# A change to a kernel

A Trainium2 kernel in raw Bass. Each change is traced through the code before it is run; then its result is given, and at the end why.

## The inputs

From the reference program:

~~~python
D_MODEL = 2048
BATCH = 1
SEQ = 256
DEPTH = 1
CHUNK = 64
D_MIX = D_MODEL
D_CONV = D_MIX // 2
D_MLSTM = D_MIX - D_CONV
CONV_K = 3
M_HEADS = 8
M_HEAD_DIM = D_MLSTM // M_HEADS
D_IN = 3 * D_CONV + 4 * D_MLSTM + 2 * M_HEADS
PEER_HEADS = 8
N_KEYS = 128
N_EXPERTS = N_KEYS * N_KEYS
PEER_TOPK = 16
PEER_QDIM = 256
PEER_HALF = PEER_QDIM // 2
PEER_BLOCK = 128
ALPHA = (2 * DEPTH) ** 0.25
BETA = (8 * DEPTH) ** -0.25
LN_EPS = 1e-5
Q_BLOCK = 128
D_MIX_2 = D_MODEL
HGRN_WIDTH = D_MIX_2 // 2
HGRN_DK = 128
HGRN_HEADS = HGRN_WIDTH // HGRN_DK
HGRN_DV = HGRN_WIDTH // HGRN_HEADS
FOX_WIDTH = D_MIX_2 - HGRN_WIDTH
FOX_HEAD_DIM = 128
FOX_HEADS = FOX_WIDTH // FOX_HEAD_DIM
D_FF = ((8 * D_MODEL // 3 + 255) // 256) * 256
CONV_WIDTH = 3
EPS = 1e-6
FOX_GATE_BIAS_OFFSET = 2.0
IN_SIZES = (HGRN_HEADS * HGRN_DK, HGRN_HEADS * HGRN_DK, HGRN_WIDTH, HGRN_WIDTH,
            FOX_WIDTH, FOX_WIDTH, FOX_WIDTH, FOX_HEADS)
D_IN_2 = sum(IN_SIZES)
def setup_inputs(seed=0):
    out = dict(first_inputs(seed))
    for name, value in second_inputs(seed + 1).items():
        if name != "x":
            out[name + "_2"] = value
    return out
def setup_inputs(seed=0):
    import zlib
    import numpy as np
    out = dict(_drawn_inputs(seed))
    spreads = {}
    factors = {'ln_in_b': 2.806,
     'conv_b': 8.0,
     'mh_norm_g': 4.107,
     'ln1_b': 3.117,
     'ln2_b': 3.267,
     'norm1_gain_2': 2.834,
     'hgrn_norm_gain_2': 7.79,
     'fox_gate_bias_2': 3.011,
     'norm2_gain_2': 11.127,
     'ffn_conv_b_2': 31.701,
     'final_norm_gain_2': 21.442}
    for name, (base, spread) in spreads.items():
        noise = np.random.default_rng([zlib.crc32(name.encode()), seed]).standard_normal(out[name].shape)
        drawn = base * np.exp(spread * noise) if base else spread * noise
        out[name] = __import__('jax').numpy.asarray(drawn.astype(out[name].dtype))
    for name, factor in factors.items():
        out[name] = (out[name] * factor).astype(out[name].dtype)
    return out
~~~

## The kernel

This version passes the check below. Parts that the changes do not touch are left out, as marked.

~~~python
from contextlib import ExitStack
import concourse.bass as bass
from concourse import mybir
F32 = mybir.dt.float32
F32R = mybir.dt.float32r
I32 = mybir.dt.int32
U32 = mybir.dt.uint32
ALU = mybir.AluOpType
ACT = mybir.ActivationFunctionType
AX = mybir.AxisListType.X
ds = bass.ds
P = 128
T = 256
TB = T // P
D = 2048
DC = D // P
W = 512
UC = 4
UNITS = DC // UC
# ... lines 20 to 40 left out
S_IN, S_OUT, S_WQ, S_IN2, S_OUT2, S_FF, S_DOWN = 0, 14, 18, 22, 36, 40, 62
# ... lines 42 to 48 left out
        self.eng, self.sem, self.passed, self.n, self.reg, self.per = eng, sem, passed, 0, None, 0
# ... lines 50 to 60 left out
        self.reg, self.per, self.at = reg, per, self.n
# ... lines 62 to 67 left out
def block_kernel(nc, inp, out):
    ctx = ExitStack()
    with ctx:
        build(nc, inp, out, ctx)
def build(nc, inp, out, ctx):
    def sem(name):
# ... lines 74 to 79 stand in the diff
        small_in = sem("small_in")
        wf_in = sem("wf_in")
        keys_in = sem("keys_in")
        stored = sem("stored")
# ... lines 84 to 93 left out
        tm_ready = sem("tm_ready")
        xt_ps = sem("xt_ps")
        xt_hi = sem("xt_hi")
        xt_lo = sem("xt_lo")
# ... lines 98 to 102 left out
        mix_lo = sem("mix_lo")
# ... lines 104 to 186 left out
    def at(name, kb, shape, dt=F32):
        return nc.alloc_sbuf_tensor_at(name, [P, *shape], dt, offset=base + int(kb * K))
    raw = [at(f"raw{k}", 8 * k, [UC, W]) for k in range(UNITS)]
    wh = [at(f"wh{k}", 32 + 8 * k, [UC, W], F32R) for k in range(2)]
    wl = [at(f"wl{k}", 48 + 8 * k, [UC, W], F32R) for k in range(2)]
    XHL = at("XHL", 64, [DC, 2, T], F32R)
    XH, XL = XHL[:, :, 0, :], XHL[:, :, 1, :]
    RES = at("RES", 96, [TB, D])
    MIX = at("MIX", 112, [DC, T])
    GAIN = at("GAIN", 112, [D])
    BIAS = at("BIAS", 120, [D])
    ident = at("ident", 128, [P])
# ... lines 199 to 207 left out
    SM = 137.25
    bgate = at("bgate", SM, [1])
    fbias = at("fbias", SM + 0.0625, [1])
    hgain = at("hgain", SM + 0.125, [DH])
# ... lines 212 to 217 stand in the diff
    lbs = at("lbs", SM + 1.34375, [H])
    lb = at("lb", SM + 1.375, [H])
    omlb = at("omlb", SM + 1.40625, [H])
    dcay = at("dcay", SM + 1.4375, [H, NCH])
# ... lines 222 to 227 stand in the diff
    mhg = at("mhg", PH + 40.5, [HW])
    wg_raw = at("wg_raw", PH + 44.5, [DC, 16])
    wg_h = at("wg_h", PH + 45.5, [DC, 16], F32R)
    wg_l = at("wg_l", PH + 46.5, [DC, 16], F32R)
# ... lines 232 to 315 left out
    PS = ctx.enter_context(nc.psum_tensor("PS", [P, 8, 512], F32))
    raw_full = [sem(f"raw_full{k}") for k in range(UNITS)]
# ... lines 318 to 322 left out
    x_in = [sem(f"x_in{tb}") for tb in range(TB)]
# ... lines 324 to 331 left out
    def split_hi(act, s, u):
        act.wait_ge(raw_full[u], (s + 1) * 16)
        if not (isinstance(s, int) and s == 0 and u < 2):
            act.wait_ge(w_free[u % 2], s * 2 + u // 2)
        act.copy(wh[u % 2][:], raw[u][:]).then_inc(hi_full[u % 2], 1)
    def split_lo(dve, s, u):
        dve.wait_ge(hi_full[u % 2], s * 2 + u // 2 + 1)
        dve.tensor_tensor(wl[u % 2][:], raw[u][:], wh[u % 2][:].bitcast(F32),
                          ALU.subtract).then_inc(lo_full[u % 2], 1)
    def slab_ready(eng, s):
        eng.wait_ge(w_free[1], s * 2 + 2)
    def lead(eng, split, s0):
        split(eng, s0, 0)
        split(eng, s0, 1)
# ... lines 346 to 371 left out
    def pe_wide_slab(pe, half, buf, x_in=None):
        pe.wait_ge(evac[buf], half)
        o, low = wide_out(buf), low_out(buf)
        for u in range(UNITS):
            k = u % 2
            pe.wait_ge(lo_full[k], half * 4 + buf * 2 + u // 2 + 1)
            if x_in:
                pe.wait_ge(x_in[0], x_in[1] + u)
            for t in range(4):
                for c in range(UC):
                    x = slice(t * P, t * P + P)
                    d = u * UC + c
                    pe.matmul(o[:, t, :], wh[k][:, c, x], XHL[:, d, :, :].rearrange("p a n -> p (a n)"),
                              start=d == 0, stop=False, skip_group_check=True)
                    m = pe.matmul(low[:, t, :], wl[k][:, c, x], XH[:, d, :], start=False,
                                  stop=d == DC - 1, skip_group_check=True)
            m.then_inc(w_free[k], 1)
    def pe_slab(pe, half, buf, cm, events=None, slab=None, x_in=None):
        if not (isinstance(half, int) and half == 0):
            pe.wait_ge(evac[buf], half)
# ... lines 392 to 398 stand in the diff
    def mm_unit(pe, u, buf, cm):
        k = u % 2
        if cm:
            o = cm_out(buf)
            for t in range(4):
                for c in range(UC):
                    x = slice(t * P, t * P + P)
                    d = u * UC + c
                    first = u == 0 and c == 0 and t % 2 == 0
                    pe.matmul(o[:, t, :], wh[k][:, c, x], XH[:, d, :], start=first, stop=False,
                              skip_group_check=True)
                    pe.matmul(o[:, t, :], wh[k][:, c, x], XL[:, d, :], start=False, stop=False,
                              skip_group_check=True)
                    m = pe.matmul(o[:, t, :], wl[k][:, c, x], XH[:, d, :], start=False,
                                  stop=d == DC - 1, skip_group_check=True)
            return m
        o = tm_out(buf)
        for tb in range(TB):
            y = slice(tb * P, tb * P + P)
            for c in range(UC):
                d = u * UC + c
                pe.matmul(o[:, tb, :], XH[:, d, y], wh[k][:, c, :], start=d == 0, stop=False,
                          skip_group_check=True)
                pe.matmul(o[:, tb, :], XH[:, d, y], wl[k][:, c, :], start=False, stop=False,
                          skip_group_check=True)
                m = pe.matmul(o[:, tb, :], XL[:, d, y], wh[k][:, c, :], start=False,
                              stop=d == DC - 1, skip_group_check=True)
        return m
    def bank4(b):
# ... lines 428 to 439 stand in the diff
        for g in range(g0, g1):
            act.wait_ge(S.xt_ps, 8 * n + g + 1)
            act.copy(x_part(XH, g), bank4(g)).then_inc(S.xt_hi, 1)
    def x_lo(dve, n, g0=0, g1=8):
        for g in range(g0, g1):
            dve.wait_ge(S.xt_hi, 8 * n + g + 1)
            dve.tensor_tensor(x_part(XL, g), bank4(g), x_part(XH, g).bitcast(F32),
                              ALU.subtract).then_inc(S.xt_lo, 1)
    def mix_hi(act, g):
        act.copy(XH[:, 4 * g:4 * g + 4, :], MIX[:, 4 * g:4 * g + 4, :]).then_inc(S.mix_hi, 1)
    def mix_lo(dve, n, g):
        dve.wait_ge(S.mix_hi, 4 * n + g + 1)
        dve.tensor_tensor(XL[:, 4 * g:4 * g + 4, :], MIX[:, 4 * g:4 * g + 4, :],
                          XH[:, 4 * g:4 * g + 4, :].bitcast(F32), ALU.subtract).then_inc(S.mix_lo, 1)
# ... lines 454 to 457 left out
    def _(sp):
        def row(v, n):
            return v.partition_broadcast(P)
        def load_x(tb):
            sp.dma_start(RES[:, tb, :], inp["x"][0].rearrange("(b p) d -> b p d", p=P)[tb]).then_inc(x_in[tb], 16)
# ... lines 463 to 474 stand in the diff
        sp.dma_start(stage[32:48, 0, :], inp["hgrn_lb_param_2"].rearrange("l (c p) -> (l c) p", p=P)).then_inc(S.stage_in, 16)
        fw = inp["ffn_conv_w_2"][0].rearrange("j (c p) -> j c p", p=P)
        sp.dma_start(stage[0:FC, 1, :], fw[0]).then_inc(S.stage_in, 16)
        sp.dma_start(stage[FC:2 * FC, 1, :], fw[1]).then_inc(S.stage_in, 16)
        sp.dma_start(stage[0:FC, 2, :], fw[2]).then_inc(S.stage_in, 16)
        sp.dma_start(stage[FC:2 * FC, 2, :], inp["ffn_conv_b_2"][0].rearrange("(c p) -> c p", p=P)).then_inc(S.stage_in, 16)
        sp.dma_start(bgate[0:16, :], inp["b_gate"].rearrange("o p -> p o")).then_inc(S.small_in, 16)
        sp.dma_start(fbias[0:H, :], inp["fox_gate_bias_2"].rearrange("o p -> p o")).then_inc(S.small_in, 16)
        sp.dma_start(hgain[:], row(inp["hgrn_norm_gain_2"][0], DH)).then_inc(S.small_in, 16)
        sp.dma_start(mhg[:], row(inp["mh_norm_g"][0], HW)).then_inc(S.small_in, 16)
        sp.dma_start(wg_raw[:], w_in[:, :, 14 * W:14 * W + 16]).then_inc(S.small_in, 16)
        def stream(s0, w, c0, n):
            with sp.Fori(0, n) as i:
                for u in range(UNITS):
                    load_unit(sp, i + s0, u, w[:, u * UC:(u + 1) * UC, ds(i * W + c0, W)])
        stream(1, w_in, 7 * W, 5)
        stream(6, w_in, 2 * W, 4)
        stream(10, w_in, 0, 2)
        stream(12, w_in, 12 * W, 2)
        stream(S_OUT, w_view(inp["w_out"]), 0, 2)
        sp.wait_ge(S.mix_lo, 4)
        sp.dma_start(GAIN[:], row(inp["ln1_g"][0], D)).then_inc(S.norm_in, 16)
        sp.dma_start(BIAS[:], row(inp["ln1_b"][0], D)).then_inc(S.norm_in, 16)
        keys = inp["peer_keys"][0].rearrange("h q n c -> (h q) n c")
        for n in range(2 * H):
            sp.dma_start(KR[:, n, :], keys[n]).then_inc(S.keys_in, 16)
        stream(S_OUT + 2, w_view(inp["w_out"]), 2 * W, 2)
        stream(S_WQ, w_view(inp["peer_wq"]), 0, 4)
        sp.wait_ge(S.scores_cp, 8)
        sp.dma_start(GAIN[:], row(inp["ln2_g"][0], D)).then_inc(S.norm_in, 16)
        sp.dma_start(BIAS[:], row(inp["ln2_b"][0], D)).then_inc(S.norm_in, 16)
        sp.wait_ge(w_free[1], 2 * S_IN2)
        sp.dma_start(GAIN3[:], row(inp["norm1_gain_2"][0], D)).then_inc(S.norm_in, 16)
        sp.wait_ge(last_full[1], 16 * (TOPK // RING))
        w_in2 = w_view(inp["w_in_2"])
        for u in range(UNITS):
            load_unit(sp, S_IN2, u, w_in2[:, u * UC:(u + 1) * UC, 2 * W:3 * W])
        sp.wait_ge(S.ffsum, 8)
        sp.dma_start(wf_raw[:], w_in2[:, :, 14 * W:14 * W + H]).then_inc(S.wf_in, 16)
        with sp.Fori(0, 1) as i:
            for u in range(UNITS):
                load_unit(sp, i + S_IN2 + 1, u, w_in2[:, u * UC:(u + 1) * UC, ds(i * W + 3 * W, W)])
        stream(S_IN2 + 2, w_in2, 0, 2)
        stream(S_IN2 + 4, w_in2, 4 * W, 2)
        stream(S_IN2 + 6, w_in2, 8 * W, 6)
        stream(S_IN2 + 12, w_in2, 6 * W, 2)
        w_out2 = w_view(inp["w_out_2"])
        def load_out(j):
            for u in range(UNITS):
                r = (u + UNITS // 2) % UNITS * UC
                load_unit(sp, S_OUT2 + j, u, w_out2[:, r:r + UC, j * W:(j + 1) * W])
        load_out(0)
        load_out(1)
        sp.wait_ge(S.mix_lo, 8)
        sp.dma_start(GAIN[:], row(inp["norm2_gain_2"][0], D)).then_inc(S.norm_in, 16)
        load_out(2)
        load_out(3)
        wgt, wup = w_view(inp["w_ffn_gate_2"]), w_view(inp["w_ffn_up_2"])
        with sp.Fori(0, FPAIRS) as i:
            for k, w in enumerate((wgt, wup)):
                for u in range(UNITS):
                    load_unit(sp, i * 2 + S_FF + k, u, w[:, u * UC:(u + 1) * UC, ds(i * W, W)])
        wdn = inp["w_ffn_down_2"][0].rearrange("(c p) (b n) -> c p b n", p=P, n=W)
# ... lines 538 to 544 stand in the diff
            sp.dma_start(out[0].rearrange("(b p) d -> b p d", p=P)[tb], RES[:, tb, :]).then_inc(S.stored, 16)
        sp.wait_ge(S.stored, 16 * TB)
    @block.gpsimd
    def _(pool):
        link = Chain(pool, S.pool_chain, S.pool_passed)
        pool.memset(stage[:], 0.0).then_inc(S.stage_clear, 1)
        link(pool.memset(ident[:], 0.0))
        pool.affine_select(ident[:], ident[:], [[1, P]], ALU.not_equal, 1.0, base=0,
# ... lines 553 to 574 left out
        def v_row(s, tb, k, first):
            if first and k == 0:
                pool.wait_ge(w_free[1], 2 * S_WQ + 8)
            if not (first and k < RING):
                wait_alone(pool, S.v_done, s * TOPK + k - RING + 1, S.pool_passed)
            gather(vb[k % RING], vidx[:, tb, :], k, inp["peer_v"][0], v_full[k % RING])
        def step(s, tb, first=False):
# ... lines 582 to 591 left out
        for k in range(TOPK):
# ... lines 593 to 598 left out
            gather(ub[k % RING], vidx[:, LAST % 2, :], k, inp["peer_v"][0], last_full[k % RING])
    @block.scalar
    def _(act):
        link = Chain(act, S.act_chain, S.act_passed)
# ... lines 603 to 613 stand in the diff
        def q_out(dst, scale):
            def f(s):
                slab_ready(act, s)
                act.activation(dst[:, 4 * (s % 2):4 * (s % 2) + 4, :], cm_out(s % 2), ACT.Copy,
                               scale=scale).then_inc(evac[s % 2], 1)
            return f
        def v_out(s):
            slab_ready(act, s)
            act.copy(VX[:, :, 4 * (s % 2):4 * (s % 2) + 4, 0:DH],
                     tm_out(s % 2).rearrange("p b (h d) -> p b h d", d=DH)).then_inc(evac[s % 2], 1)
        def o_out(s):
            slab_ready(act, s)
            act.activation(OG[:, :, W * (s % 2):W * (s % 2) + W], tm_out(s % 2),
                           ACT.Sigmoid).then_inc(evac[s % 2], 1)
        def gate_log(n, x):
            act.wait_ge(S.gate_abs, n + 1)
            link(act.activation(x, x, ACT.Exp, scale=-1.0))
            act.activation(x, x, ACT.Ln, bias=1.0).then_inc(S.gate_ln, 1)
# ... lines 632 to 667 left out
        def keys_turned():
            for n in range(4):
                act.wait_ge(S.keyT_ps, n + 1)
                act.copy(KX[:, 4 * n:4 * n + 4, :],
# ... lines 672 to 676 left out
        run_slabs(act, split_hi, S_OUT, 4, plan([(1, 2, bound_exp), (3, 2, keys_turned)]), True)
        split_hi(act, S_WQ, 1)
        root(4, rstd[:])
        x_hi(act, 1)
        def pq_out(s):
            slab_ready(act, s)
            j = s - S_WQ
            act.copy(PQ[:, 4 * j:4 * j + 4, :], cm_out(s % 2)).then_inc(evac[s % 2], 1)
        def scores_out(q):
            for tb in range(TB):
                n = TB * q + tb
                act.wait_ge(S.score_ps, n + 1)
                act.copy(SC[:, tb, 2 * q:2 * q + 2, :, :],
                         PS[:, 4 + n % 4, :].rearrange("p (h c k) -> p h c k", h=2, c=2)).then_inc(S.scores_cp, 1)
# ... lines 691 to 697 stand in the diff
            [(1, 2, lambda: soft(0, 0))]))
        scores_out(3)
        def weigh(n, tb, first=False, rows=range(TOPK)):
# ... lines 701 to 703 left out
            for k in rows:
                if not first:
                    act.wait_ge(S.v_done, (n - 1) * TOPK + k + 1)
                act.activation(diag[:, k, :], ident[:], ACT.Copy, scale=ew[:, tb, k:k + 1]).then_inc(S.diag_ready, 1)
# ... lines 708 to 718 left out
        root(5, rstd[:, 0:1])
        root(6, rstd[:, 0:1])
        x_hi(act, 2, 0, 4)
        split_hi(act, S_IN2, 0)
        root(7, rstd[:, 1:2])
# ... lines 724 to 726 left out
        def wf_split():
            act.wait_ge(S.wf_in, 16)
            act.copy(wf_h[:], wf_raw[:]).then_inc(S.wf_hi, 1)
# ... lines 730 to 744 left out
        def gq_out(s):
            slab_ready(act, s)
            j = s % 2
            act.activation(part(G_Q, j), cm_out(j), ACT.Copy, scale=SCALE).then_inc(evac[j], 1)
            act.wait_ge(S.ke_arg, j + 1)
            act.activation(part(G_E, j), part(G_E, j), ACT.Exp).then_inc(S.expe_ready, 1)
        def nb_exp(j):
            act.wait_ge(S.q_decayed, j + 1)
            act.activation(part(G_K, j), part(G_B, j), ACT.Exp, scale=-1.0).then_inc(S.expnb_ready, 1)
        def fqk_out(dst, scale):
            def f(s):
                slab_ready(act, s)
                act.wait_ge(S.k_decayed, 2)
                act.activation(part(dst, s % 2), cm_out(s % 2), ACT.Copy, scale=scale).then_inc(evac[s % 2], 1)
            return f
        def tm_copy(dst):
            def f(s):
                slab_ready(act, s)
                act.copy(dst[:, :, W * (s % 2):W * (s % 2) + W], tm_out(s % 2)).then_inc(evac[s % 2], 1)
# ... lines 764 to 769 left out
        def g_step(n):
            if n < H:
# ... lines 772 to 776 left out
                act.copy(KE[CHUNK:P, 1, :], kt[CHUNK:P, 0, :]).then_inc(S.g_ke, 1)
            if n >= 2:
                act.wait_ge(S.g_o, n - 1)
                act.copy(GO[:, n - 2, :, :], PS[:, 7, 0:T].rearrange("p (b d) -> p b d", b=TB)).then_inc(S.g_ocp, 1)
        def a_step(n):
            if 2 <= n < H + 2:
# ... lines 783 to 786 left out
                act.copy(PM2[:, g % 2, :], PS[:, 5, 0:384]).then_inc(S.a_pTcp, 1)
# ... lines 788 to 822 left out
        def gate_copy(n, s):
            slab_ready(act, s)
            act.copy(FG[:], high_out(0)).then_inc(S.ff_gate, 1)
        def up_copy(n, s):
            slab_ready(act, s)
            act.copy(FU[:], high_out(1)).then_inc(S.ff_value, 1)
# ... lines 829 to 848 left out
        def down_hi(j, s, u0=0, u1=UNITS):
            for u in range(u0, u1):
                split_hi(act, s, u)
                act.copy(ah[u % 2][:], FA[:, ds(j * UNITS + u, 1), :].rearrange("p o n -> p (o n)")
                         if not isinstance(j, int) else FA[:, j * UNITS + u, :]).then_inc(S.ah_full, 1)
# ... lines 854 to 860 left out
        for tb in range(TB):
            act.wait_ge(S.summed, tb + 1)
            act.activation(NRM[:, tb, :], RES[:, tb, :], ACT.Square, accum_out=msq[:, tb:tb + 1]).then_inc(S.squares, 1)
            root(12 + tb, rstd[:, tb:tb + 1])
    @block.vector
    def _(dve):
        link = Chain(dve, S.dve_chain, S.dve_passed)
        def inverse_root(n, x, src, eps):
            dve.tensor_scalar(x, src, eps, None, ALU.add).then_inc(S.square_ready, 1)
# ... lines 870 to 877 left out
        def layer_norm(n, norms_in, ready):
            moments()
            inverse_root(n, rstd[:], mv[:, :, 1], LN_EPS)
            dve.wait_ge(S.norm_in, norms_in)
            for tb in range(TB):
                link(dve.scalar_tensor_tensor(RES[:, tb, :], RES[:, tb, :], mv[:, tb, 0:1], GAIN[:],
                                              ALU.subtract, ALU.mult))
                link(dve.scalar_tensor_tensor(RES[:, tb, :], RES[:, tb, :], rstd[:, tb:tb + 1], BIAS[:],
                                              ALU.mult, ALU.add), ready)
        def rms_norm(n, dst, norms_in, ready):
            moments()
            link(dve.tensor_tensor(msq[:], mv[:, :, 0], mv[:, :, 0], ALU.mult))
            link(dve.tensor_tensor(msq[:], msq[:], mv[:, :, 1], ALU.add))
            inverse_root(n, rstd[:], msq[:], RMS_EPS)
            dve.wait_ge(S.norm_in, norms_in)
            for tb in range(TB):
                dve.scalar_tensor_tensor(dst[:, tb, :], RES[:, tb, :], rstd[:, tb:tb + 1], GAIN[:],
                                         ALU.mult, ALU.mult).then_inc(ready, 1)
        def x_lead(n, s0):
            x_lo(dve, n, 0, 5)
            split_lo(dve, s0, 1)
            x_lo(dve, n, 5, 8)
        for tb in range(TB):
            dve.wait_ge(x_in[tb], 16)
            for q in range(4):
                a = row_stats(tb, q)
# ... lines 904 to 918 stand in the diff
        def h_out(s):
            slab_ready(dve, s)
            j = s % 2
            z = ZC[:, 4 * j:4 * j + 4, :]
            link(dve.tensor_tensor(z[:, :, 2:], z[:, :, 2:], cm_out(j), ALU.mult), evac[j])
            for t in range(4 * j, 4 * j + 4):
                dve.tensor_scalar(MIX[:, t, :], ZC[:, t, 2:], cols[:, 0, 16 + t:17 + t], cols[:, 0, 24 + t:25 + t],
                                  ALU.mult, ALU.add)
            for tap in (1, 0):
                link(dve.engine_nop())
                for t in range(4 * j, 4 * j + 4):
                    dve.scalar_tensor_tensor(MIX[:, t, :], ZC[:, t, tap:tap + T],
                                             cols[:, 0, 8 * tap + t:8 * tap + t + 1], MIX[:, t, :],
                                             ALU.mult, ALU.add)
# ... lines 933 to 944 left out
        def wg_split():
            dve.wait_ge(S.wg_hi, 1)
            dve.tensor_tensor(wg_l[:], wg_raw[:], wg_h[:].bitcast(F32), ALU.subtract).then_inc(S.wg_lo, 1)
# ... lines 948 to 1002 left out
        def m_norm(tb):
            hh = HN[:, tb, :, 0:DH]
            for h in range(H):
                a = dve.tensor_scalar(HN[:, tb, h, 0:DH], HN[:, tb, h, 0:DH], hmv[:, h, 0:1], hr[:, h:h + 1],
                                      ALU.subtract, ALU.mult)
            link(a)
            link(dve.tensor_tensor(hh, hh, mhg[:].rearrange("p (h d) -> p h d", d=DH), ALU.mult))
        def m_gate(half):
            dve.wait_ge(evac[half], 7)
            for tb in range(TB):
                hh = HN[:, tb, 4 * half:4 * half + 4, 0:DH]
                og = OG[:, tb, half * W:(half + 1) * W].rearrange("p (h d) -> p h d", d=DH)
                a = dve.tensor_tensor(hh, hh, og, ALU.mult)
            link(a, S.m_y)
# ... lines 1017 to 1022 stand in the diff
            [(10, 1, lambda: m_stats(0)), (10, 2, lambda: m_norm(0)), (11, 1, lambda: m_stats(1)), (11, 2, lambda: m_norm(1)),
             (13, 1, lambda: m_gate(0))]))
        split_lo(dve, S_OUT, 0)
        mix_lo(dve, 0, 0)
        split_lo(dve, S_OUT, 1)
        m_gate(1)
        mix_lo(dve, 0, 1)
        mix_lo(dve, 0, 2)
        mix_lo(dve, 0, 3)
        def res_add(scale):
            def f(s):
                slab_ready(dve, s)
                q = s - (S_OUT if s < S_OUT2 else S_OUT2)
                r = RES[:, :, q * W:(q + 1) * W]
                link(dve.scalar_tensor_tensor(r, r, scale, tm_out(s % 2), ALU.mult, ALU.add), evac[s % 2])
# ... lines 1038 to 1043 left out
        def bound_arg():
            link(dve.tensor_tensor(lbm[:], cols[:, 0, 32:40], cols[:, 0, 40:48], ALU.max))
            dve.tensor_tensor(lb0[:], cols[:, 0, 32:40], lbm[:], ALU.subtract)
            link(dve.tensor_tensor(lb1[:], cols[:, 0, 40:48], lbm[:], ALU.subtract), S.lb_arg)
# ... lines 1048 to 1099 left out
        def dot_rows(n, tb, k0=0, k1=TOPK):
            for k in range(k0, k1):
                dve.wait_ge(u_full[k % RING], (n * (TOPK // RING) + k // RING + 1) * 16)
                dve.tensor_tensor_reduce(ub[k % RING][:], ub[k % RING][:], RES[:, tb, :], 1.0, 0.0, ALU.mult,
                                         ALU.add, dots[:, tb, k:k + 1]).then_inc(S.dot_done, 1)
# ... lines 1105 to 1189 left out
        def add_sums(tb, scale):
            for b in range(4):
                r = RES[:, tb, b * W:(b + 1) * W]
                dve.scalar_tensor_tensor(r, r, scale, PS[:, 4 * tb + b, :], ALU.mult, ALU.add).then_inc(S.ffsum, 1)
            dve.wait_ge(S.ffsum, 4 * tb + 4)
        def second_norms(tb):
# ... lines 1196 to 1201 left out
            dve.wait_ge(S.norm_in, 96)
            link(dve.scalar_tensor_tensor(RES[:, tb, :], RES[:, tb, :], mv[:, tb, 0:1], GAIN[:],
                                          ALU.subtract, ALU.mult))
            link(dve.scalar_tensor_tensor(RES[:, tb, :], RES[:, tb, :], r1, BIAS[:], ALU.mult, ALU.add))
# ... lines 1206 to 1208 left out
            link(dve.bn_aggr(mv[:, tb, :], stats[:, tb, :, :]))
            m1 = msq[:, tb:tb + 1]
            link(dve.tensor_tensor(m1, mv[:, tb, 0:1], mv[:, tb, 0:1], ALU.mult))
            link(dve.tensor_tensor(m1, m1, mv[:, tb, 1:2], ALU.add))
            inverse_root(6 + 2 * tb, r1, m1, RMS_EPS)
            dve.scalar_tensor_tensor(NRM[:, tb, :], RES[:, tb, :], r1, GAIN3[:], ALU.mult,
                                     ALU.mult).then_inc(S.tm_ready, 1)
        link(dve.tensor_scalar(RES[:, 1, :], RES[:, 1, :], ALPHA, None, ALU.mult))
# ... lines 1217 to 1224 left out
        dve.wait_ge(S.acc_done, 1)
        add_sums(1, 1.0)
        last_row(DVE_ROWS[-1])
# ... lines 1228 to 1234 stand in the diff
        dve.engine_nop().then_inc(S.nrm_used, 1)
        def wf_split():
            dve.wait_ge(S.wf_hi, 1)
            dve.tensor_tensor(wf_l[:], wf_raw[:], wf_h[:].bitcast(F32), ALU.subtract).then_inc(S.wf_lo, 1)
# ... lines 1239 to 1243 left out
        def f_fix(j):
            dve.wait_ge(evac[j], S_IN2 // 2 + 1)
            for h in range(4 * j, 4 * j + 4):
                a = dve.tensor_scalar(G_F[:, h, :], G_F[:, h, :], omlb[:, h:h + 1], lb[:, h:h + 1], ALU.mult, ALU.add)
            link(a, S.f_ready)
        def f_cumulate(j):
            dve.wait_ge(S.lnf_ready, j + 1)
            for h in range(4 * j, 4 * j + 4):
                a = dve.tensor_tensor_scan(G_B[:, h, :], smask[:], G_E[:, h, :], 0.0, ALU.mult, ALU.add)
            link(a, S.b_ready)
        def q_fix(j):
            hs = slice(4 * j, 4 * j + 4)
# ... lines 1256 to 1259 left out
            link(dve.tensor_tensor(ec, bcast(last, [4 * NCH, CHUNK]), bc, ALU.subtract), S.ke_arg)
# ... lines 1261 to 1309 left out
        def g_gate(half):
            dve.wait_ge(evac[half], S_OUT2 // 2)
# ... lines 1312 to 1400 left out
        def down_lo(j, s, u0=0, u1=UNITS):
            for u in range(u0, u1):
                split_lo(dve, s, u)
                dve.wait_ge(S.ah_full, j * UNITS + u + 1)
                dve.tensor_tensor(al[u % 2][:], FA[:, ds(j * UNITS + u, 1), :].rearrange("p o n -> p (o n)")
                                  if not isinstance(j, int) else FA[:, j * UNITS + u, :],
                                  ah[u % 2][:].bitcast(F32), ALU.subtract).then_inc(S.al_full, 1)
# ... lines 1408 to 1412 left out
        for tb in range(TB):
            dve.wait_ge(S.down_done, tb + 1)
            for b in range(4):
                r = RES[:, tb, b * W:(b + 1) * W]
                a = dve.tensor_tensor(r, r, PS[:, 4 * tb + b, :], ALU.add)
            link(a, S.summed)
        dve.wait_ge(S.norm_in, 128)
        for tb in range(TB):
            r1 = rstd[:, tb:tb + 1]
            dve.wait_ge(S.squares, tb + 1)
            link(dve.tensor_scalar(msq[:, tb:tb + 1], msq[:, tb:tb + 1], 1.0 / D, None, ALU.mult))
            inverse_root(12 + tb, r1, msq[:, tb:tb + 1], RMS_EPS)
            dve.scalar_tensor_tensor(RES[:, tb, :], RES[:, tb, :], r1, GAIN[:], ALU.mult, ALU.mult).then_inc(S.final, 1)
# ... lines 1426 to 1432 stand in the diff
            for a in range(3):
                m = pe.transpose(PS[:, 7, a * P:a * P + P], stage[:, a, :], ident[:])
            m.then_inc(S.cols_ps, 1)
        def gate_logits(width, h, l, ready):
            pe.wait_ge(ready, 1)
            o = PS[0:width, 6, 0:T]
            for d in range(DC):
                pe.matmul(o, h[:, d, :], XH[:, d, :], start=d == 0, stop=False)
                pe.matmul(o, l[:, d, :], XH[:, d, :], start=False, stop=False)
                m = pe.matmul(o, h[:, d, :], XL[:, d, :], start=False, stop=d == DC - 1)
            m.then_inc(S.gate_ps, 1)
        def forgets_down():
            pe.wait_ge(S.gates_ready, 1)
            pe.wait_ge(S.cols_ready, 1)
            pe.matmul(PS[0:H, 7, 0:T], ident[0:16, H:16], LS1[0:16, :], start=True, stop=True).then_inc(S.gates_low, 1)
        def gates_return(n, src):
            pe.wait_ge(S.gates_cm, n + 1)
            for tb in range(TB):
                m = pe.transpose(PS[:, 6, tb * P:tb * P + P], src[:, tb * P:tb * P + P], ident[:])
# ... lines 1452 to 1475 left out
        def turn_heads(half, src, y, turned, mix):
# ... lines 1477 to 1479 left out
            for tb in range(TB):
                for k in range(4):
                    m = pe.transpose(PS[:, 6 + tb, k * P:k * P + P], src(tb, 4 * half + k), ident[:])
# ... lines 1483 to 1489 left out
        def turn_keys():
            pe.wait_ge(S.keys_in, 16 * 2 * H)
            pe.wait_ge(S.mix_y, 2)
            for n in range(4):
                for k in range(4):
                    m = pe.transpose(PS[:, 4 + n, k * P:k * P + P], KR[:, 4 * n + k, :], ident[:])
                m.then_inc(S.keyT_ps, 1)
        m_events = plan(
            [(1, 1, turn_columns)],
            [(*slot(GATES1), lambda: gate_logits(16, wg_h, wg_l, S.wg_lo)), (*slot(GATES1 + 1), forgets_down),
             (*slot(GATES1 + 2), lambda: gates_return(0, BP1))],
# ... lines 1501 to 1510 stand in the diff
            pe.wait_ge(evac[q % 2], (S_WQ + q) // 2 + 1)
            for tb in range(TB):
                n = TB * q + tb
                if n >= 4:
                    pe.wait_ge(S.scores_cp, n - 3)
                for k in range(4):
                    m = pe.matmul(PS[:, 4 + n % 4, k * P:k * P + P], PQ[:, 4 * q + k, tb * P:tb * P + P],
                                  KX[:, 4 * q + k, :], start=True, stop=True)
# ... lines 1519 to 1525 stand in the diff
            for k in range(TOPK):
                pe.wait_ge(v_full[k % RING], (n * (TOPK // RING) + k // RING + 1) * 16)
                pe.wait_ge(S.diag_ready, n * TOPK + k + 1)
                for b in range(4):
                    m = pe.matmul(PS[:, 4 * tb + b, :], diag[:, k, :], vb[k % RING][:, b * W:(b + 1) * W],
# ... lines 1531 to 1538 left out
        for j, k in enumerate(PE_ROWS):
            if j == 6:
                turn_x(pe, 2, NRM, (0,))
            pe.wait_ge(last_full[k % RING], (k // RING + 1) * 16)
            pe.wait_ge(S.diag_ready, LAST * TOPK + j + 1)
            for b in range(4):
                m = pe.matmul(PS[:, 4 + b, :], diag[:, k, :], ub[k % RING][:, b * W:(b + 1) * W],
# ... lines 1546 to 1549 left out
        turn_x(pe, 2, NRM, (1,))
# ... lines 1551 to 1594 left out
        def a_step(n):
# ... lines 1596 to 1603 left out
            if n < H:
# ... lines 1605 to 1609 left out
                for tb, (a, b) in enumerate(((0, P), (P, 384))):
                    y = slice(tb * P, tb * P + P)
                    pe.matmul(PS[:, 4, a:b], FQ[:, n, y], FK[:, n, 0:b - a], start=True, stop=False)
                    m = pe.matmul(PS[:, 4, a:b], bcast(ident[:, n:n + 1], [P]), RA2[:, 0:b - a], start=False, stop=True)
                m.then_inc(S.a_scores, 1)
            if n >= 3:
# ... lines 1616 to 1621 left out
                v = slice(g * DH, (g + 1) * DH)
# ... lines 1623 to 1625 left out
        in2_events = plan(
            [(*slot(GATES2), lambda: gate_logits(H, wf_h, wf_l, S.wf_lo)),
             (*slot(GATES2 + 2), lambda: gates_return(1, BP2))],
            [(*slot(HEADS2 + n), lambda n=n: g_step(n)) for n in range(H + 2)],
            [(*divmod(ATTN + n, UNITS), lambda n=n: a_step(n)) for n in range(H + 3)],
            [(13, 2, lambda: g_turn(0))])
# ... lines 1632 to 1641 stand in the diff
        pe_wide_slab(pe, S_FF // 2, 1)
        with pe.Fori(1, FPAIRS) as i:
            for k in range(2):
                pe_wide_slab(pe, i + S_FF // 2, k)
        def down(j, s, first=False, last=False):
            for u in range(UNITS):
                k = u % 2
                pe.wait_ge(lo_full[k], s * 2 + u // 2 + 1)
                pe.wait_ge(S.al_full, j * UNITS + u + 1)
                for tb in range(TB):
                    y = slice(tb * P, tb * P + P)
                    if first and u == 0:
                        pe.wait_ge(evac[tb], S_DOWN // 2)
                    for b in range(4):
                        o = PS[:, 4 * tb + b, :]
                        for n, (x, w) in enumerate(((ah, wh), (ah, wl), (al, wh))):
                            m = pe.matmul(o, x[k][:, y], w[k][:, b, :], start=first and u == 0 and n == 0,
                                          stop=last and u == UNITS - 1 and n == 2, skip_group_check=True)
                    if last and u == UNITS - 1:
                        m.then_inc(S.down_done, 1)
                if not (last and u == UNITS - 1):
# ... lines 1663 to 1685 left out
~~~

## The check

Each version is built for the chip and then run in the instruction-level simulator with its race detector on. The run must end, and the outputs must be finite and agree with the reference within bounds. A version can fail by a data race, a semaphore race, a deadlock, NaN or inf, wrong values, a read of memory that it has not written, or a refusal by the build. The simulator fills memory that was never written with NaN and refuses most reads of bytes that still belong to an earlier tile.

## Change 1, to the kernel above

~~~diff
--- before.py
+++ after.py
@@ -74,6 +74,11 @@
         return ctx.enter_context(nc.semaphore(name))
     class S:
         gain_in = sem("gain_in")
+        gb_in = sem("gb_in")
+        gb_ps = sem("gb_ps")
+        gb_cols = sem("gb_cols")
+        shift_ready = sem("shift_ready")
+        xhat = sem("xhat")
         norm_in = sem("norm_in")
         stage_clear = sem("stage_clear")
         stage_in = sem("stage_in")
@@ -212,6 +217,8 @@
     mv = at("mv", SM + 0.75, [TB, 2])
     rstd = at("rstd", SM + 0.8125, [TB])
     msq = at("msq", SM + 0.84375, [TB])
+    nshift = at("nshift", SM + 0.9375, [TB])
+    gbc = at("gbc", SM + 0.96875, [2 * DC])
     lb0 = at("lb0", SM + 1.25, [H])
     lb1 = at("lb1", SM + 1.28125, [H])
     lbm = at("lbm", SM + 1.3125, [H])
@@ -222,6 +229,8 @@
     PH = 139
     ZC = at("ZC", PH, [H, T + 2])
     QT = at("QT", PH + 8.25, [H, T])
+    GB = at("GB", PH + 8.25, [P])
+    XA = at("XA", PH + 17, [4, T])
     KT = at("KT", PH + 16.25, [H, T])
     VX = at("VX", PH + 24.25, [TB, H, DH + 2])
     OG = at("OG", PH + 32.5, [TB, HW])
@@ -392,7 +401,7 @@
         for u in range(UNITS):
             pe.wait_ge(lo_full[u % 2], half * 4 + buf * 2 + u // 2 + 1)
             if x_in:
-                pe.wait_ge(x_in[0], x_in[1] + u)
+                pe.wait_ge(x_in[0], x_in[1] + u * x_in[2])
             mm_unit(pe, u, buf, cm).then_inc(w_free[u % 2], 1)
             for f in (events or {}).get((slab, u), ()):
                 f()
@@ -428,12 +437,14 @@
         return PS[:, b, :].rearrange("p (c n) -> p c n", n=P)
     def turn_x(pe, n, src, tbs=(0, 1)):
         for tb in tbs:
-            pe.wait_ge(S.tm_ready, 2 * n + tb + 1)
+            pe.wait_ge(S.tm_ready, 2 * n + tb - 1)
             for q in range(4):
                 for c in range(4):
                     m = pe.transpose(bank4(4 * tb + q)[:, c, :], src[:, tb, (4 * q + c) * P:(4 * q + c + 1) * P],
                                      ident[:])
                 m.then_inc(S.xt_ps, 1)
+    def x_wide(d):
+        return PS[:, d // 2, (d % 2) * T:(d % 2) * T + T]
     def x_part(x, g):
         return x[:, 4 * (g % 4):4 * (g % 4) + 4, (g // 4) * P:(g // 4 + 1) * P]
     def x_hi(act, n, g0=0, g1=8):
@@ -463,12 +474,14 @@
         def load_first(u):
             load_unit(sp, 0, u, w_in[:, u * UC:(u + 1) * UC, 6 * W:7 * W])
         load_x(0)
+        sp.dma_start(GB[0:DC, :], inp["ln_in_g"].rearrange("(c p) -> c p", p=P)).then_inc(S.gb_in, 16)
+        sp.dma_start(GB[DC:2 * DC, :], inp["ln_in_b"].rearrange("(c p) -> c p", p=P)).then_inc(S.gb_in, 16)
         load_x(1)
-        sp.dma_start(GAIN[:], row(inp["ln_in_g"], D)).then_inc(S.gain_in, 16)
-        sp.dma_start(BIAS[:], row(inp["ln_in_b"], D)).then_inc(S.norm_in, 16)
         w_in = w_view(inp["w_in"])
         for u in range(UNITS):
             load_first(u)
+        sp.dma_start(GAIN[:], row(inp["ln_in_g"], D)).then_inc(S.gain_in, 16)
+        sp.dma_start(BIAS[:], row(inp["ln_in_b"], D)).then_inc(S.norm_in, 16)
         sp.wait_ge(S.stage_clear, 1)
         sp.dma_start(stage[0:24, 0, :], inp["conv_w"][0].rearrange("j (c p) -> (j c) p", p=P)).then_inc(S.stage_in, 16)
         sp.dma_start(stage[24:32, 0, :], inp["conv_b"][0].rearrange("(c p) -> c p", p=P)).then_inc(S.stage_in, 16)
@@ -538,7 +551,7 @@
         with sp.Fori(0, NDOWN) as i:
             for u in range(UNITS):
                 load_unit(sp, i + S_DOWN, u, wdn[ds(i * UNITS + u, 1)].rearrange("o p b n -> (o p) b n"))
-        sp.wait_ge(S.tm_ready, 8)
+        sp.wait_ge(S.tm_ready, 6)
         sp.dma_start(GAIN[:], row(inp["final_norm_gain_2"], D)).then_inc(S.norm_in, 16)
         for tb in range(TB):
             sp.wait_ge(S.final, tb + 1)
@@ -603,11 +616,28 @@
         def root(n, x):
             act.wait_ge(S.square_ready, n + 1)
             act.activation(x, x, ACT.Sqrt).then_inc(S.root_ready, 1)
+        def centre_x(tb):
+            act.wait_ge(S.shift_ready, tb + 1)
+            for q in range(4):
+                y = slice(q * W, q * W + W)
+                act.activation(RES[:, tb, y], RES[:, tb, y], ACT.Identity, bias=nshift[:, tb:tb + 1],
+                               scale=rstd[:, tb:tb + 1]).then_inc(S.xhat, 1)
+        def first_hi(u):
+            act.wait_ge(S.xt_ps, 5 + u)
+            for d in range(u * UC, u * UC + UC):
+                a = act.activation(XH[:, d, :], x_wide(d), ACT.Identity, bias=gbc[:, DC + d:DC + d + 1],
+                                   scale=gbc[:, d:d + 1])
+            a.then_inc(S.xt_hi, 2)
         root(0, rstd[:, 0:1])
         root(1, rstd[:, 1:2])
-        x_hi(act, 0, 0, 4)
-        lead(act, split_hi, S_IN)
-        x_hi(act, 0, 4, 8)
+        centre_x(0)
+        split_hi(act, S_IN, 0)
+        centre_x(1)
+        act.wait_ge(S.gb_cols, 1)
+        first_hi(0)
+        split_hi(act, S_IN, 1)
+        for u in range(1, UNITS):
+            first_hi(u)
         def wg_split():
             act.wait_ge(S.small_in, 80)
             act.copy(wg_h[:], wg_raw[:]).then_inc(S.wg_hi, 1)
@@ -691,7 +721,7 @@
         def soft(n, par):
             act.wait_ge(S.soft_arg, n + 1)
             act.activation(eexp[:], tops[:], ACT.Exp, bias=nmx[:, 0:1], accum_out=esum[:]).then_inc(S.soft_exp, 1)
-        act.wait_ge(S.tm_ready, 4)
+        act.wait_ge(S.tm_ready, 2)
         run_slabs(act, split_hi, S_WQ, 4, plan(
             each(pq_out, S_WQ, 4),
             [(q + 1, 0, lambda q=q: scores_out(q)) for q in range(3)],
@@ -904,15 +934,34 @@
             link(a)
             link(dve.bn_aggr(mv[:, tb, :], stats[:, tb, :, :]))
             inverse_root(tb, rstd[:, tb:tb + 1], mv[:, tb, 1:2], LN_EPS)
-        dve.wait_ge(S.gain_in, 16)
-        for tb in range(TB):
-            link(dve.scalar_tensor_tensor(RES[:, tb, :], RES[:, tb, :], mv[:, tb, 0:1], GAIN[:],
-                                          ALU.subtract, ALU.mult))
+            link(dve.scalar_tensor_tensor(nshift[:, tb:tb + 1], mv[:, tb, 0:1], -1.0, rstd[:, tb:tb + 1],
+                                          ALU.mult, ALU.mult), S.shift_ready)
+            if tb == 0:
+                dve.wait_ge(S.gb_ps, 1)
+                dve.tensor_copy(gbc[:], PS[:, 7, 0:2 * DC]).then_inc(S.gb_cols, 1)
+                dve.wait_ge(S.gb_cols, 1)
+        def first_lo(u):
+            dve.wait_ge(S.xt_ps, 5 + u)
+            for c in range(UC):
+                d = u * UC + c
+                a = dve.tensor_scalar(XA[:, c, :], x_wide(d), gbc[:, d:d + 1], gbc[:, DC + d:DC + d + 1],
+                                      ALU.mult, ALU.add)
+            link(a)
+            dve.wait_ge(S.xt_hi, 2 * u + 2)
+            dve.tensor_tensor(XL[:, u * UC:u * UC + UC, :], XA[:], XH[:, u * UC:u * UC + UC, :].bitcast(F32),
+                              ALU.subtract).then_inc(S.xt_lo, 2)
+            dve.wait_ge(S.xt_lo, 2 * u + 2)
+        def residual_gain(tb):
+            dve.wait_ge(S.gain_in, 16)
+            link(dve.tensor_tensor(RES[:, tb, :], RES[:, tb, :], GAIN[:], ALU.mult))
+        def residual_bias(tb):
             dve.wait_ge(S.norm_in, 16)
-            link(dve.scalar_tensor_tensor(RES[:, tb, :], RES[:, tb, :], rstd[:, tb:tb + 1], BIAS[:],
-                                          ALU.mult, ALU.add), S.tm_ready)
+            link(dve.tensor_tensor(RES[:, tb, :], RES[:, tb, :], BIAS[:], ALU.add))
         split_lo(dve, S_IN, 0)
-        x_lead(0, S_IN)
+        first_lo(0)
+        split_lo(dve, S_IN, 1)
+        for u in range(1, UNITS):
+            first_lo(u)
         def c_out(s):
             slab_ready(dve, s)
             link(dve.tensor_copy(ZC[:, 4 * (s % 2):4 * (s % 2) + 4, 2:], cm_out(s % 2)), evac[s % 2])
@@ -1017,6 +1066,8 @@
         run_slabs(dve, split_lo, S_IN, 14, plan(
             [(6 + j, 3, lambda j=j: (c_out, h_out, b_out)[j // 2](6 + j)) for j in range(6)],
             [(0, 1, m_clear), (1, 0, wg_split), (1, 1, columns_out)],
+            [(3, 2 * tb, lambda tb=tb: residual_gain(tb)) for tb in range(TB)],
+            [(3, 2 * tb + 1, lambda tb=tb: residual_bias(tb)) for tb in range(TB)],
             [(*slot(GATES1), lambda: gate_sigmoid(0, 16, LG1, LA1, LS1, bgate)), (*slot(GATES1 + 1), m_cumulate),
              (*slot(GATES1 + 2), m_columns)],
             [(*divmod(HEADS1 + 2 * h, UNITS), lambda h=h: m_head(h)) for h in range(H)],
@@ -1228,7 +1279,7 @@
         second_norms(1)
         split_lo(dve, S_IN2, 0)
         x_lo(dve, 2, 4, 5)
-        dve.wait_ge(S.tm_ready, 6)
+        dve.wait_ge(S.tm_ready, 4)
         split_lo(dve, S_IN2, 1)
         x_lo(dve, 2, 5, 8)
         dve.wait_ge(S.xt_lo, 24)
@@ -1426,7 +1477,15 @@
     @block.tensor
     def _(pe):
         pe.wait_ge(S.ident_ready, 1)
-        turn_x(pe, 0, RES)
+        pe.wait_ge(S.gb_in, 32)
+        pe.transpose(PS[:, 7, 0:2 * DC], GB[0:2 * DC, :], ident[0:2 * DC, 0:2 * DC]).then_inc(S.gb_ps, 1)
+        pe.wait_ge(S.gb_cols, 1)
+        for tb in range(TB):
+            for q in range(4):
+                pe.wait_ge(S.xhat, 4 * tb + q + 1)
+                for d in range(4 * q, 4 * q + 4):
+                    m = pe.transpose(x_wide(d)[:, tb * P:tb * P + P], RES[:, tb, d * P:d * P + P], ident[:])
+                m.then_inc(S.xt_ps, 1)
         def turn_columns():
             pe.wait_ge(S.stage_in, 7 * 16)
             pe.wait_ge(S.xt_lo, 8)
@@ -1501,10 +1560,10 @@
             [(*divmod(HEADS1 + 2 * h, UNITS), lambda h=h: m_head(h)) for h in range(H + 1)],
             [(13, 2, lambda: m_turn(0))])
         for s in range(S_IN, S_OUT):
-            pe_slab(pe, s // 2, s % 2, s not in (4, 5, 12, 13), m_events, s, (S.xt_lo, 5) if s == 0 else None)
+            pe_slab(pe, s // 2, s % 2, s not in (4, 5, 12, 13), m_events, s, (S.xt_lo, 2, 2) if s == 0 else None)
         out_events = plan([(0, 0, lambda: m_turn(1)), (3, 2, turn_keys)])
         for s in range(S_OUT, S_OUT + 4):
-            pe_slab(pe, s // 2, s % 2, False, out_events, s - S_OUT, (S.mix_lo, 1) if s == S_OUT else None)
+            pe_slab(pe, s // 2, s % 2, False, out_events, s - S_OUT, (S.mix_lo, 1, 1) if s == S_OUT else None)
         pe.wait_ge(S.keyT, 4)
         turn_x(pe, 1, RES)
         def scores(q):
@@ -1519,7 +1578,7 @@
                 m.then_inc(S.score_ps, 1)
         wq_events = plan([(q + 1, 0, lambda q=q: scores(q)) for q in range(3)])
         for s in range(S_WQ, S_WQ + 4):
-            pe_slab(pe, s // 2, s % 2, True, wq_events, s - S_WQ, (S.xt_lo, 13) if s == S_WQ else None)
+            pe_slab(pe, s // 2, s % 2, True, wq_events, s - S_WQ, (S.xt_lo, 13, 1) if s == S_WQ else None)
         scores(3)
         pe.wait_ge(S.scores_cp, 8)
         def v_rows(n, tb, start=False):
@@ -1632,10 +1691,10 @@
         for s in range(S_IN2, S_OUT2):
             n = s - S_IN2
             pe_slab(pe, s // 2, s % 2, n not in (4, 5, 10, 11, 12, 13), in2_events, n,
-                    (S.xt_lo, 21) if n == 0 else None)
+                    (S.xt_lo, 21, 1) if n == 0 else None)
         for s in range(S_OUT2, S_OUT2 + 4):
             pe_slab(pe, s // 2, s % 2, False, plan([(0, 0, lambda: g_turn(1))]), s - S_OUT2,
-                    (S.mix_lo, 5) if s == S_OUT2 else None)
+                    (S.mix_lo, 5, 1) if s == S_OUT2 else None)
         pe.wait_ge(S.mix_y, 4)
         turn_x(pe, 3, NRM)
         pe_wide_slab(pe, S_FF // 2, 0, (S.xt_lo, 29))
~~~

### Trace

1. Hunks in order.
- Semaphores gb_in, gb_ps, gb_cols, shift_ready and xhat are added.
- SBUF: `nshift` (8 B) and `gbc` (128 B) go after `msq`. `GB` (512 B) goes over QT and `XA` (4 KiB) over KT.
- `pe_slab` takes a step, `x_in[1] + u * x_in[2]`. `turn_x` waits for `2 * n + tb - 1`. `x_wide(d)` is half a bank.
- SP: GB loads are added, GAIN/BIAS loads move behind the first weights, and the final tm_ready wait goes from 8 to 6.
- ACT: `centre_x` and `first_hi` are added; its tm_ready wait goes from 4 to 2.
- DVE: `nshift`, the `gbc` copy, `first_lo` and the residual gain/bias events at slab 3; its tm_ready wait goes from 6 to 4.
- PE: gain/bias transpose in bank 7, wide transposes in banks 0..7, and steps in the tuples.

2. Space. SM = 137.25 KiB. `nshift` begins at +0.9375 and ends before +0.96875. `gbc` ends at +1.09375, below `lb0` at +1.25, and `msq` ends near +0.852. XA covers PH+17..21, inside KT (16.25..24.25). GB covers PH+8.25..8.75, inside QT. The placement of `stage` and other early buffers is left out.

3. GB path. The two DMAs write partitions 0..15 and 16..31. PE waits `gb_in, 32`, the full total of both, so an intermediate count cannot pass. The input is [32,128], the identity [32,32] and the output [128,32] in bank 7. Column d is gain and 16+d is bias, which matches `gbc[:, d:d + 1]` and `gbc[:, DC + d:DC + d + 1]`. DVE waits gb_ps 1, copies, then waits gb_cols 1 before using the columns as scalars. PE and ACT wait gb_cols too, so bank 7 is not rewritten under the copy.

4. Statistics and centring. `nshift` = mean * -1 * rstd. Could rstd be stale on DVE? The tail of `inverse_root` is left out, but `second_norms` consumes `r1` directly after it. ACT waits `shift_ready, tb + 1`. Those values follow the statistics reads of RES, so the in-place write is ordered. x*rstd + nshift is the normalised row.

5. Start-up cycles. ACT runs root 0, root 1, centre 0, split 0, centre 1, the gb_cols wait, first_hi(0), split 1, first_hi(1..3). DVE runs stats 0, shift 1, the gbc copy, stats 1, shift 2, split_lo 0, first_lo(0), split_lo 1, first_lo(1..3). Root 1 needs only stats 1, which needs gb_ps, and that needs only DMA and ident. Centre 1 needs shift 2, issued before DVE's first wait on hi_full. PE needs xhat 1..8 and gives xt_ps 1..8. No cycle among these.

6. Transposes by number. For tb 0, q 0 writes d 0..3 in banks 0,1 and q 3 writes banks 6,7, giving xt_ps 4. For tb 1, q 0 gives 5. `first_hi(0)` waits for 5 and reads banks 0,1 complete. A middle unit, u=2, waits for 7 and reads banks 4,5. The last, u=3, waits for 8 and reads 6,7. PE is then at later banks or finished, so it does not touch the banks being read.

7. The low part. `first_lo(u)` fills XA with four tensor_scalar operations, links the last, waits `xt_hi, 2 * u + 2`, subtracts into XL and waits `xt_lo, 2 * u + 2`. The next unit overwrites XA only after that wait. ACT queue completion is FIFO, so the increment on its fourth activation covers all four. XL = XA − XH absorbs rounding differences between the engines. Each access has at most one PSUM tensor input and writes 4-byte SBUF data.

8. Do ACT and DVE meet in one bank? Both wait only `xt_ps, 5 + u` and then read the same `x_wide(d)`. Formerly `x_lo` waited for xt_hi, so DVE followed ACT in each bank. The Trainium skill's PSUM page says that two engines in one bank and quadrant collide on silicon, reads against reads included. This is real exposure on a chip. For the checked run there is no write in the pair, so the bytes have no ordinary data race. Whether the detector counts two reads as a bank conflict is not settled by the printed lines. It stays open as the main risk.

9. Slab 0 against late reads. PE unit 0 waits xt_lo 2, unit 1 waits 4, unit 2 waits 6 and unit 3 waits 8. At 2, XH and XL chunks 0..3 exist and both engines have finished banks 0,1. The definition of `cm_out(0)` is left out. Its shape of four T-wide tiles needs two banks, and if these are 0,1 the early start is clean. Slab 1 begins after xt_lo 8. Old slab 0 started after five g-groups, so the old wait alone does not decide the bank question.

10. Increments of 2. `a.then_inc(S.xt_hi, 2)` gives 2,4,6,8, all ordered on one engine, and later waits 8n+g+1 keep their base of 8. The skill overview lists compute increments as 1. Whether the builder takes 2 is not shown, so this leaves a small refusal risk.

11. tm_ready. The first norm no longer increments it. `turn_x` n=1 waits for 1,2, n=2 for 3,4 and n=3 for 5,6. ACT 2, DVE 4 and SP 6 drop by the same 2. Waits in omitted lines cannot be checked.

12. Residual. Gain/bias run in slab 3: tb 0 at units 0,1 and tb 1 at 2,3. DVE already waited xt_ps 8, so PE's RES reads and ACT's writes precede. Links order multiply then add. GAIN/BIAS lie over MIX, but `h_out` writes MIX only from slab 8, behind the waits of these links. The ln1 reload waits `mix_lo, 4`, later still, so norm_in 16 can come only from the first BIAS. Result: xhat*g + b, used by `res_add` from S_OUT on.

13. Overlays. QT's writer is ACT after `slab_ready` of slab 0, behind PE's read of GB. The KT writer is behind PE's xt_lo 8 wait, which follows the last XA read. Both are ordered.

14. Weighing. No printed cycle, wrong count or unordered write is found. The riskiest new access is the shared read of banks 2u and 2u+1 by ACT and DVE; it is a bank conflict only if the detector counts reads, and no line orders it. The early slab write is closed by `x_in[1] + u * x_in[2]` with (2, 2), given banks 0,1. The forecast is a pass, with the double read as the likely spoiler.

Verdict before the run: it passes the check (chance of passing: 66 in 100).

### Result

The version failed with a data race.

~~~text
PsumBankConflict: PSUM bank conflict (core 0): Activation READ(PS) and the earlier DVE READ(PS) both use PSUM bank 0, partitions 0-31, and nothing orders them: the earlier instruction is DVE instruction #20 and engine Activation is only synchronized with DVE instructions through #17.
Prior Instruction I-2854 : DVE TensorScalarPtr out=[dt.float32@XA_90_set+256:[[1024, 128], [1, 256]]] in=[dt.float32@PS_set+256:[[4096, 128], [1, 256]], dt.float32@gbc_79_set+1:[[32, 128], [1, 1]], dt.float32@gbc_79_set+17:[[32, 128], [1, 1]]] op0=AluOpType.mult reverse0=False op1=AluOpType.add reverse1=False apply_transpose=False is_tensor_scalar_addr=False is_scalar_tensor_tensor=False is_tensor_tensor_scan=False negate_second_output=False 
Current Instruction I-1517 : ACT Activation wait:S[xt_ps]>=5 out=[dt.float32r@XHL_57_set:[[8192, 128], [1, 256]]] in=[dt.float32@PS_set:[[4096, 128], [1, 256]], dt.float32@gbc_79_set+16:[[32, 128], [1, 1]], dt.float32@gbc_79_set:[[32, 128], [1, 1]], 0] func=ActivationFunctionType.Identity 
~~~

## Trying a fix

Step 8 found this. DVE #20 is `first_lo(0)` with d=1 (XA+256, PS+256); the Activation is `first_hi(0)` with d=0. Both read bank 0 behind `xt_ps` 5. The `xt_hi` wait must precede the DVE reads, as in `x_lo`, rather than only the subtraction.

~~~diff
--- before.py
+++ after.py
@@ -943,4 +943,5 @@
         def first_lo(u):
             dve.wait_ge(S.xt_ps, 5 + u)
+            dve.wait_ge(S.xt_hi, 2 * u + 2)
             for c in range(UC):
                 d = u * UC + c
@@ -948,5 +949,4 @@
                                       ALU.mult, ALU.add)
             link(a)
-            dve.wait_ge(S.xt_hi, 2 * u + 2)
             dve.tensor_tensor(XL[:, u * UC:u * UC + UC, :], XA[:], XH[:, u * UC:u * UC + UC, :].bitcast(F32),
                               ALU.subtract).then_inc(S.xt_lo, 2)
~~~

ACT's fourth activation raises `xt_hi` to 2u+2, so DVE reads banks 2u and 2u+1 only after ACT has left them, while ACT moves to later banks. ACT's work before that increment needs only statistics, `gb_cols` and transposes, all earlier on DVE, so no cycle forms. No count or space changes. What remains is a fault behind this one: an overlay or tm_ready wait in a left-out line, or `cm_out(0)` outside banks 0 and 1. Chance of passing: 82 in 100.

The patched version passed the check.

The run confirms the moved wait cures the fault; the patched version was not run on a chip. It gives up the overlap of both engines' reads within one unit. "The `xt_hi` wait must precede the DVE reads" is too narrow: ACT waiting for DVE's reads would also order them. "needs only statistics, `gb_cols` and transposes, all earlier on DVE" is false: transposes run on PE, and `split_hi` waits for `raw_full`.

## Why change 1 failed

The rule is in the Trainium skill's PSUM page: two engines on one bank and 32-partition quadrant must be ordered, reads included. Before the change `x_lo` kept it by waiting for `xt_hi` before it touched `bank4(g)`.

By the same lines units 1 to 3 were exposed in banks 2 to 7. On trn2 the page reports `PSUM_COLLISION` and mostly wrong data for overlapping ScalarE and VectorE reads.

The trace in hindsight. Step 8 found the exact pair and quoted the gate. It also cited the page that includes reads against reads, then called the checker's view of two reads unsettled. An unordered pair under a page rule should have decided the forecast; step 14 instead weighed it as a likely spoiler to a pass. Its words "a bank conflict only if the detector counts reads" are false: by the page the two reads conflict on the chip, whatever the detector counts.

Step 5 holds as to cycles. Step 6 checked the readers only against PE, which is half of the bank question. Step 10 worried about increments of 2; the failing build reached simulation and the patched version keeps them and passes, so that doubt is closed for the check.

To carry over. When a change lets ACT and DVE each read the same PSUM bank and 32-partition quadrant after the same producer wait, look for waits that order the two readers, directly or through another engine; without them it is a bank conflict even though neither writes.
